# A change to a kernel

A Trainium2 kernel in raw Bass. Each change is traced through the code before it is run; then its result is given, and at the end why.

## The inputs

From the reference program:

~~~python
D_MODEL = 1024
BATCH = 1
SEQ = 512
DEPTH = 2
DEC_BATCH = 8
DEC_SEQ = 8
PAST_LEN = 1024
PAGE_SIZE = 128
D_A = D_MODEL // 2
CONV_W = 3
HD_B = 64
D_B = D_MODEL // 2
H_B = D_B // HD_B
R_W = 64
R_A = 64
R_G = 128
N_SHIFT = 3 * D_B + R_W + R_A + R_G
LNX_EPS = 64e-5
H_C = 4
DH_C = 64
Q_W = 2 * H_C * DH_C
K_W = 2 * H_C * DH_C
D_C = H_C * 2 * DH_C
SUBLN_EPS = 1e-5
Q_BLOCK = 128
N_IN = 3 * D_A + N_SHIFT + Q_W + K_W + D_C + 3 * D_MODEL
D_FF = 2816
NORM_EPS = 1e-6
kernel_name = 'hybrid_conv_rwkv7_diffattn_decoder_step'
~~~

The reference program's inputs, by name, type and shape:

~~~text
x_prompt: float32 [1, 512, 1024]
x_sample: float32 [8, 8, 1024]
cache_k: float32 [2, 80, 128, 8, 64]
cache_v: float32 [2, 80, 128, 4, 128]
state_wkv: float32 [2, 8, 8, 64, 64]
state_shift: float32 [2, 8, 1792]
state_conv: float32 [2, 8, 2, 512]
page_table: int32 [8, 8]
ffn1_norm: float32 [2, 1024]
ffn1_w_gate: float32 [2, 1024, 2816]
ffn1_w_up: float32 [2, 1024, 2816]
ffn1_w_down: float32 [2, 2816, 1024]
mix_norm: float32 [2, 1024]
w_in: float32 [2, 1024, 7936]
conv_w: float32 [2, 3, 512]
tm_mu: float32 [2, 1792]
w_up_w: float32 [2, 64, 512]
w0: float32 [2, 512]
a_up_w: float32 [2, 64, 512]
a0: float32 [2, 512]
g_up_w: float32 [2, 128, 512]
k_k: float32 [2, 512]
k_a: float32 [2, 512]
r_k: float32 [2, 8, 64]
lnx_w: float32 [2, 512]
lnx_b: float32 [2, 512]
lam_q1: float32 [2, 64]
lam_k1: float32 [2, 64]
lam_q2: float32 [2, 64]
lam_k2: float32 [2, 64]
subln_w: float32 [2, 128]
w_branch_a: float32 [2, 512, 1024]
w_branch_b: float32 [2, 512, 1024]
w_branch_c: float32 [2, 512, 1024]
w_out: float32 [2, 1024, 1024]
ffn2_norm: float32 [2, 1024]
ffn2_w_gate: float32 [2, 1024, 2816]
ffn2_w_up: float32 [2, 1024, 2816]
ffn2_w_down: float32 [2, 2816, 1024]
final_norm: float32 [1024]
~~~

## The kernel

This version passes the check below. Parts that the changes do not touch are left out, as marked.

~~~python
import math
from contextlib import ExitStack
import numpy as np
import concourse.bass as bass
from concourse import mybir
F32 = mybir.dt.float32
F32R = mybir.dt.float32r
I32 = mybir.dt.int32
ALU = mybir.AluOpType
ACT = mybir.ActivationFunctionType
AX = mybir.AxisListType
ds = bass.ds
P = 128
L = 2
D = 1024
KD = D // P
# ... lines 17 to 20 left out
TP, NB, TS = 512, 8, 8
NS = NB * TS
NT = TP + NS
NH = NT // 2
DB = 512
CB = DB // P
NSHIFT = 3 * DB + 256
CZ = NSHIFT // P
# ... lines 29 to 34 left out
HC, MAPS = 4, 8
W = 64
NW = NT // W
NEG = -1.0e30
FILL_PROMPT = 12
# ... lines 40 to 81 left out
    first = np.where(tt < TP, tt % W == 0, tt % TS == 0)
# ... lines 83 to 91 left out
class Steps:
    def __init__(self, sem, stage, book, new):
        self.sem, self.stage, self.book, self.new = sem, stage, book, new
        self.n, self.per, self.it, self.start = 0, 0, None, 0
# ... lines 96 to 99 left out
        self.it, self.n = it, self.start
# ... lines 101 to 104 left out
        self.it, self.n = None, self.start + turns * per
    def did(self, ins, name=None):
        ins.then_inc(self.sem, 1)
        self.n += 1
        if name is not None:
            assert self.new.get((self.stage, name), self.n) == self.n, (self.stage, name)
            self.new[(self.stage, name)] = self.n
# ... lines 112 to 118 left out
    def at(self, name):
        return self.credit + self.book.get((self.stage, name), 1)
    def wait(self, eng, name, it=0):
        v = self.credit + self.book.get((self.stage, name), 1)
        per = self.book.get((self.stage, "per"), 0)
        if not isinstance(it, int) or it:
            v = it * per + v
        eng.wait_ge(self.sem, v)
class Weights:
    def __init__(self, core, steps, given):
        self.core = core
        self.A, self.V, self.Q = steps
# ... lines 131 to 148 left out
        count = self.load(j, src)
        self.freed[j] = f"lo{key}"
        self.block(key, self.core.raw_block[j][:, 0:src.shape[1], :], j, count)
    def send(self, sp, upto):
        core = self.core
        for n in range(self.sent, upto):
            j, src, free = self.loads[n]
            if n >= self.given:
                if free is not None:
                    sp.wait_ge(self.V.sem, self.V.at(free))
                sp.dma_start(core.raw_block[j][:, 0:src.shape[1], :], src).then_inc(core.block_in[j], 16)
        self.sent = upto
    def high(self, act):
        n = self.next.get("high", 0)
        if n == len(self.order):
            return
        self.next["high"] = n + 1
        key, tile, j, count, made = self.order[n]
        if j is not None:
            act.wait_ge(self.core.block_in[j], count)
        if made is not None:
            act.wait_ge(self.V.sem, self.V.at(made))
        if n >= 3:
            act.wait_ge(self.Q.sem, self.Q.at(f"used{self.order[n - 3][0]}"))
        out = self.core.slot_hi[n % 3][:, 0:tile.shape[1], :]
        self.A.did(act.activation(out, tile, ACT.Copy), f"hi{key}")
    def low(self, dve):
        n = self.next.get("low", 0)
        if n == len(self.order):
            return
        self.next["low"] = n + 1
        key, tile, j, count, made = self.order[n]
        hi, lo = (t[n % 3][:, 0:tile.shape[1], :] for t in (self.core.slot_hi, self.core.slot_lo))
        dve.wait_ge(self.A.sem, self.A.at(f"hi{key}"))
        self.V.did(dve.tensor_tensor(lo, tile, hi.bitcast(F32), ALU.subtract), f"lo{key}")
# ... lines 184 to 186 left out
class Sevens:
    def __init__(self, core, weights, steps, tag, before):
        self.core, self.weights, self.tag, self.before = core, weights, tag, before
        self.A, self.V, self.Q, self.G = steps
        self.at = {}
# ... lines 192 to 202 left out
        self.at[p] = (n11, n12, n21, n22, j22)
    def block(self, p, name):
        w, core = self.weights, self.core
# ... lines 206 to 234 left out
    def before_it(self, p):
        last = p - 2 if p == self.first + 1 else p - 1
        return last if last >= 0 else None
    def sums_t31(self, dve, p):
        core, V = self.core, self.V
        n11, n12, n21, n22, j22 = self.at[p]
        raw = core.raw_block
        dve.wait_ge(core.block_in[1], n12)
        dve.wait_ge(core.block_in[j22], n22)
# ... lines 244 to 246 left out
        dve.wait_ge(core.block_in[0], n11)
        V.did(dve.tensor_tensor(raw[1][:], raw[1][:], raw[0][:], ALU.subtract), f"t1_{p}")
    def sum_t2(self, dve, p):
        core, V = self.core, self.V
# ... lines 251 to 259 left out
        for _ in range(2):
            self.weights.high(act)
    def vector_first(self, dve):
        for _ in range(2):
            self.weights.low(dve)
    def sum_t4(self, dve, p):
        core, V = self.core, self.V
        dve.wait_ge(core.block_in[2], self.at[p][2])
# ... lines 268 to 270 left out
        core = self.core
# ... lines 272 to 277 left out
        core = self.core
# ... lines 279 to 302 left out
        core, V, tag = self.core, self.V, self.tag
        E, D = core.E[1], core.D[0]
# ... lines 305 to 322 left out
        V, tag = self.V, self.tag
# ... lines 324 to 326 left out
        first = before != "pair"
# ... lines 328 to 343 left out
        core, tag, ahead = self.core, self.tag, lambda: self.weights.high(act)
# ... lines 345 to 362 left out
        core, V, tag, p = self.core, self.V, self.tag, self.first
# ... lines 364 to 415 left out
class FeedForward(Sevens):
    def __init__(self, core, l, which, weights, steps, first, tag, next_tag, before, next_vec, last=False, own_vec=None):
        super().__init__(core, weights, steps, tag, before)
        self.l, self.first, self.next_tag, self.next_vec, self.last = l, first, next_tag, next_vec, last
# ... lines 420 to 428 left out
        rows = lambda n: core.io[which + n].rearrange("l (c p) n -> p (l c) n", p=P)
# ... lines 430 to 447 left out
        self.after = f"ev{tag}1_{KD - 1}"
# ... lines 449 to 456 left out
        V = self.V
# ... lines 458 to 476 left out
        core = self.core
# ... lines 478 to 495 left out
    def high(self, act, h, q):
        p = self.first + h * HF + q
        act.wait_ge(self.V.sem, self.V.at(f"prod_{p}"))
        self.A.did(act.activation(self.a_hi[:, q, :], self.prod[:], ACT.Copy), f"ah_{p}")
    def scalar(self, act, carried):
        core, ahead = self.core, lambda: self.weights.high(act)
# ... lines 502 to 544 left out
        core, c = self.core, ORDER[j]
# ... lines 546 to 556 left out
    def low(self, dve, h, q):
        p = self.first + h * HF + q
        dve.wait_ge(self.A.sem, self.A.at(f"ah_{p}"))
        self.V.did(dve.tensor_tensor(self.a_lo[:, q, :], self.prod[:], self.a_hi[:, q, :].bitcast(F32), ALU.subtract),
                   f"{self.tag}a{h}_{q}")
    def add_down(self, dve, h, j):
        core = self.core
# ... lines 564 to 568 left out
        core, V, ahead = self.core, self.V, lambda: self.weights.low(dve)
# ... lines 570 to 634 left out
        core = self.core
# ... lines 636 to 646 left out
class Project(Sevens):
    def __init__(self, core, l, runs, dest, weights, steps, first, tag, before, spills):
        super().__init__(core, weights, steps, tag, before)
        self.l, self.first, self.dest, self.spills, self.next_tag = l, first, dest, spills, None
# ... lines 651 to 663 left out
    def sync(self, sp):
        core, V = self.core, self.V
        self.weights.send(sp, self.weights.sent + 8)
        sp.wait_ge(V.sem, V.at(f"{self.tag}acc{KD - 1}"))
        sp.dma_start(core.x_d, core.x[:]).then_inc(core.spilled, 16)
        self.weights.send(sp, self.sends)
        last = self.first + self.pairs - 1
        sp.wait_ge(V.sem, V.at(f"loB22_{last}"))
        sp.wait_ge(V.sem, V.at(f"loT1_{last}"))
# ... lines 673 to 676 left out
        sp.wait_ge(core.spilled, 16 * self.spills)
# ... lines 678 to 704 left out
    def vector(self, dve, carried, follow):
        V, ahead = self.V, lambda: self.weights.low(dve)
        r = self.core.rstd
        one, two = (slice(0, NH), slice(NH, NT))
# ... lines 709 to 712 left out
        for p in range(self.first + 1, self.first + self.pairs):
# ... lines 714 to 732 left out
            if later:
                dve.wait_ge(V.sem, V.at(f"c12_{p - 1}"))
                scale(p - 1, 1, slice(0, NT))
# ... lines 736 to 740 left out
        scale(p, 1, slice(0, NT))
    def pool(self, pool, carried):
        pass
class Merge:
    def __init__(self, core, l, y, y_hi, y_lo, m_hi, m_lo, tile, weights, steps, next_tag, next_vec):
        self.core, self.l, self.weights = core, l, weights
        self.y, self.y_hi, self.y_lo, self.m_hi, self.m_lo = y, y_hi, y_lo, m_hi, m_lo
        self.A, self.V, self.Q, self.G = steps
        self.gates = [tile(f"gate{i}", [P, 3, NT]) for i in range(3)]
        self.part, self.acc = tile("part", [P, NT]), tile("acc", [P, NT])
# ... lines 751 to 755 left out
        for n in range(self.branches):
            weights.plain(f"br{n}", wb[n % 3][:, :, n // 3 * P:(n // 3 + 1) * P])
# ... lines 758 to 762 left out
        self.after = f"evm{KD - 2}"
        self.tag = "merge"
    def sync(self, sp):
        core, V = self.core, self.V
        for n in range(self.branches):
            self.weights.send(sp, self.sends[n])
            if n == 6:
                sp.dma_start(core.x[:], core.x_d).then_inc(core.spilled, 16)
        self.weights.send(sp, self.sends[-1])
    def products(self, pe, key, hi, lo, out, first, last, ready):
        pe.wait_ge(self.V.sem, self.V.at(f"lo{key}"))
        w_hi, w_lo = self.weights.pieces(key)
        for c in range(4):
            if ready is not None:
                ready(c)
            for half in range(2):
                t, o = slice(half * NH, half * NH + NH), out[:, half, 0:NH]
                pe.matmul(o, w_hi[:, c, :], hi[:, c, t], start=(first and c == 0), stop=False)
                pe.matmul(o, w_hi[:, c, :], lo[:, c, t], start=False, stop=False)
                mm = pe.matmul(o, w_lo[:, c, :], hi[:, c, t], start=False, stop=(last and c == 3))
        self.Q.did(mm, f"used{key}")
    def tensor(self, pe):
# ... lines 785 to 815 stand in the diff
                A.did(act.activation(self.m_hi[:, c, :], self.acc[:], ACT.Copy), f"mhi{c}")
                if c + 3 < KD:
                    self.gates_for(act, c + 3)
# ... lines 819 to 830 left out
        core, c = self.core, ORDER[j]
        act.wait_ge(self.V.sem, self.V.at(f"evm{j}"))
        core.tail_act(act, j, c, self.A, self.V, self.next_tag, self.next_vec)
        core.part(act, c, self.A, self.next_tag, self.next_vec)
    def gates_for(self, act, c):
# ... lines 836 to 859 stand in the diff
        ahead = lambda: self.weights.low(dve)
        def gated(n):
            c, b = divmod(n, 3)
            out = core.D[n % 2][:, :, 0:NH]
            dve.wait_ge(Q.sem, Q.at(f"usedbr{n}"))
            if b == 0:
# ... lines 866 to 868 left out
                V.did(dve.tensor_tensor(two(self.acc[:]), out, two(self.gates[c % 3][:, b, :]), ALU.mult), f"evb{n}")
# ... lines 870 to 872 left out
            V.did(dve.tensor_tensor(two(self.part[:]), out, two(self.gates[c % 3][:, b, :]), ALU.mult), f"evb{n}")
            dve.wait_ge(V.sem, V.at(f"evb{n}"))
            V.did(dve.tensor_tensor(self.acc[:], self.acc[:], self.part[:], ALU.add), f"ab{c}" if b == 1 else f"acc{c}")
        def rest(n):
# ... lines 877 to 883 stand in the diff
            if j == 0:
                dve.wait_ge(core.spilled, 16)
            xs = two(core.x[:, ORDER[j], :])
            V.did(dve.tensor_tensor(xs, core.D[j % 2][:, :, 0:NH], xs, ALU.add), f"evm{j}")
        for n in range(self.branches):
            if n:
                gated(n - 1)
# ... lines 891 to 898 stand in the diff
                    gated(self.branches - 1)
                ahead()
                if j == b == 0:
# ... lines 902 to 908 left out
                        core.sums_lo(dve, j // 2 - 1, A, V, self.next_tag)
        add_out(KD - 1)
        core.tail_low(dve, ORDER[KD - 1], A, V, self.next_tag, self.next_vec)
# ... lines 912 to 917 stand in the diff
    def __init__(self, nc, ctx, io, book):
        self.nc, self.io, self.book, self.new = nc, io, book, {}
        def sem(name):
            return ctx.enter_context(nc.semaphore(name))
# ... lines 922 to 933 left out
        self.stores = [sem(f"stores{i}") for i in range(2)]
        self.f_loaded = [sem("f_loaded0"), sem("f_loaded1")]
        self.f_hi, self.f_lo, self.f_done, self.f_out = sem("f_hi"), sem("f_lo"), sem("f_done"), sem("f_out")
# ... lines 937 to 946 stand in the diff
        at = BASE
        def fixed(name, shape, dt=F32):
            nonlocal at
            t = self.place(name, shape, at, dt)
# ... lines 951 to 963 left out
        at = BASE + 5120
# ... lines 965 to 968 left out
        self.xw = self.place("x_weighted", [P, KD, NT], at - 2 * KD * 4 * NT)
# ... lines 970 to 973 left out
        self.r0 = at
        half = 4 * 4 * P
        spot = lambda name, i, dt=F32: self.place(name, [P, 4, P], self.ring + i * half, dt)
        self.s_at = self.r0 + 36 * 4 * NT
        s_bytes = 4 * 4 * 4 * NH
        self.raw_block = [spot("block11", 0), spot("block12", 2), spot("block21", 1), spot("block22a", 3),
                          self.place("block22b", [P, 4, P], self.s_at + 2 * s_bytes)]
        assert self.s_at + 2 * s_bytes + half <= LIMIT - 2 * 4 * NT
        self.slot_hi = [spot(f"slot_hi{i}", 4 + 2 * i, F32R) for i in range(3)]
        self.slot_lo = [spot(f"slot_lo{i}", 5 + 2 * i, F32R) for i in range(3)]
        self.t2, self.t3 = spot("sum2", 10), spot("sum3", 11)
        self.s_hi = self.place("s_hi", [P, 4, 4, NH], self.s_at, F32R)
        self.s_lo = self.place("s_lo", [P, 4, 4, NH], self.s_at + s_bytes, F32R)
        self.s_raw = self.place("s_raw", [P, 4, 4, NH], self.s_at + s_bytes)
        self.temps = self.r0 + 22 * 4 * NT
        self.sq, self.acc = (self.place(n, [P, NT], LIMIT - (i + 1) * 4 * NT) for i, n in enumerate(("norm_sq", "norm_acc")))
        self.gates_d = nc.dram_tensor("gates_scratch", (P, 3 * KD, NT), F32).ap()
        self.x_d = nc.dram_tensor("x_scratch", (P, KD, NT), F32).ap()
        self.D = [ctx.enter_context(nc.psum_tensor(f"dense{s}", [P, 2, 512], F32)) for s in range(2)]
        self.E = [ctx.enter_context(nc.psum_tensor(f"extra{s}", [P, 2, 512], F32)) for s in range(2)]
    def place(self, name, shape, offset, dt=F32):
        return self.nc.alloc_sbuf_tensor_at(name, shape, dt, offset=offset)
    def region(self, prefix, at):
        here = [at]
        def tile(name, shape, dt=F32):
            t = self.place(f"{prefix}_{name}", shape, here[0], dt)
            here[0] += (4 * int(np.prod(shape[1:])) + 31) // 32 * 32
            assert here[0] <= LIMIT, (prefix, name, here[0])
            return t
        tile.at = here
        return tile
    def steps(self, sem, stage):
        return Steps(sem, stage, self.book, self.new)
    def barrier(self):
        self.nc.all_engine_barrier(sems_to_clear=self.all_sems)
    def credits(self, pool, steps=()):
        give = [(self.part_lo, 1), (self.w_split, 2), (self.mm_done, 2), (self.evac[0], 1), (self.evac[1], 1)]
        give += [(s.sem, s.credit) for s in steps if s.credit]
# ... lines 1012 to 1017 left out
        for i, (sem, n) in enumerate(sems):
# ... lines 1019 to 1026 left out
    def split_lo(self, dve, k, s, n=KD):
        dve.wait_ge(self.w_hi, 2 * k + s + 1)
        dve.tensor_tensor(self.wlo[s][:, 0:n, :], self.raw[s][:, 0:n, :], self.whi[s][:, 0:n, :].bitcast(F32), ALU.subtract)\
           .then_inc(self.w_split, 1)
    def products(self, pe, k, s, hi, lo, out, bank_use=None, first=True, last=True, ready=None):
        pe.wait_ge(self.w_split, 2 * k + s + 3)
        if bank_use is not None:
            pe.wait_ge(self.evac[bank_use[0]], bank_use[1])
        chunks = hi.shape[1]
        for c in range(chunks):
            if ready is not None:
                ready(c)
            w_hi, w_lo = self.whi[s][:, c, :], self.wlo[s][:, c, :]
            for half in range(2):
                t = slice(half * NH, (half + 1) * NH)
                o = out[:, half, 0:NH]
                pe.matmul(o, w_hi, hi[:, c, t], start=(first and c == 0), stop=False)
                pe.matmul(o, w_hi, lo[:, c, t], start=False, stop=False)
                mm = pe.matmul(o, w_lo, hi[:, c, t], start=False, stop=(last and c == chunks - 1))
        mm.then_inc(self.mm_done, 1)
# ... lines 1047 to 1055 left out
    def fill_lo(self, dve, k):
        dve.wait_ge(self.f_hi, k + 1)
        dve.tensor_tensor(self.wlo[k % 2][:], self.raw[k % 2][:], self.whi[k % 2][:].bitcast(F32), ALU.subtract)\
           .then_inc(self.f_lo, 1)
    def fill_products(self, pe, units):
        for k in range(units):
            pe.wait_ge(self.f_lo, k + 1)
            if k:
                pe.wait_ge(self.f_out, k)
            for c in range(KD):
                w_hi, w_lo = self.whi[k % 2][:, c, :], self.wlo[k % 2][:, c, :]
                for half in range(2):
                    t = slice(half * NH, (half + 1) * NH)
# ... lines 1069 to 1075 left out
    def fill_out(self, dve, k, stage):
        dve.wait_ge(self.f_done, k + 1)
        if k >= 2:
# ... lines 1079 to 1096 stand in the diff
        k0 = 0
        for n, (pairs, unroll, finish, enter, *written) in enumerate(segments):
            last = n == len(segments) - 1
            turns = pairs // unroll - last
# ... lines 1101 to 1114 left out
            if last:
# ... lines 1116 to 1121 left out
    def sums(self, pool, q, A, G, tag):
# ... lines 1123 to 1126 left out
        G.did(pool.tensor_tensor(s(2), s(0), s(2), ALU.subtract), f"{tag}s3{q}")
        pool.wait_ge(G.sem, G.at(f"{tag}s3{q}"))
        G.did(pool.tensor_tensor(s(0), s(0), s(3), ALU.subtract), f"{tag}s2{q}")
# ... lines 1130 to 1134 left out
    def sums_lo(self, dve, q, A, V, tag):
        dve.wait_ge(A.sem, A.at(f"{tag}shi{q}"))
        V.did(dve.tensor_tensor(self.s_lo[:, :, q, :], self.s_raw[:, :, q, :], self.s_hi[:, :, q, :].bitcast(F32), ALU.subtract), f"{tag}slo{q}")
    def tail_act(self, act, j, c, A, V, tag, vec, plain=False):
# ... lines 1139 to 1144 left out
        act.wait_ge(V.sem, V.at(f"{tag}acc{j - 1}" if j else f"{tag}zero"))
        A.did(act.activation(self.sq[:], one(self.x), ACT.Square), f"{tag}sq{j}")
    def tail_low(self, dve, c, A, V, tag, vec):
        one = lambda t: t[:, c, :]
        dve.wait_ge(A.sem, A.at(f"{tag}hi{c}"))
        V.did(dve.scalar_tensor_tensor(one(self.h_lo), one(self.x), vec[:, c:c + 1], one(self.h_hi).bitcast(F32),
                                       ALU.mult, ALU.subtract), f"{tag}lo{c}")
    def tail_acc(self, dve, j, A, V, tag):
        dve.wait_ge(A.sem, A.at(f"{tag}sq{j}"))
        dve.wait_ge(V.sem, V.at(f"{tag}acc{j - 1}" if j else f"{tag}zero"))
        V.did(dve.tensor_tensor(self.acc[:], self.acc[:], self.sq[:], ALU.add), f"{tag}acc{j}")
    def stat_pe(self, pe, tag, V, Q):
        if tag != "given":
            pe.wait_ge(V.sem, V.at(f"{tag}acc{KD - 1}"))
        for half in range(2):
            mm = pe.matmul(self.E[0][:, half, 0:NH], self.ones[:], self.acc[:, half * NH:(half + 1) * NH],
# ... lines 1161 to 1167 left out
    def stat_dve(self, dve, tag, next_tag, A, V, Q, half):
# ... lines 1169 to 1171 left out
        if half == 0 and next_tag is not None:
            dve.wait_ge(Q.sem, Q.at(f"{tag}stat"))
            V.did(dve.memset(self.acc[:], 0.0), f"{next_tag}zero")
    def dense(self, name, make, given=0):
        nc = self.nc
        steps = A, V, Q, G = self.stage_steps(name)
        weights = Weights(self, (A, V, Q), given)
# ... lines 1179 to 1203 left out
    def setup(self):
        nc, io, ev = self.nc, self.io, self.evac
        tile = self.region("setup", self.r0)
        rows = [tile(f"rows{l}", [P, P]) for l in range(L)]
# ... lines 1208 to 1211 left out
        A, V, Q, G = self.stage_steps("setup")
# ... lines 1213 to 1227 left out
        with nc.Block() as block:
# ... lines 1229 to 1235 left out
            def vectors_in(eng, l):
                for n, (r, c) in VEC.items():
                    eng.dma_start(rows[l][r:r + c, :], views[n][l * c:(l + 1) * c, :]).then_inc(vectors, 16)
# ... lines 1239 to 1278 left out
            def _(act):
                vectors_in(act, 0)
                act.dma_start(rows[L - 1][NVEC:NVEC + KD, :], io["final_norm"].rearrange("(c p) -> c p", p=P)).then_inc(vectors, 16)
# ... lines 1282 to 1329 left out
    def stage_steps(self, stage, turns=False):
# ... lines 1331 to 1335 left out
    def early_pages(self):
        KB = 4 * NT
        at = [a for lo, hi in ((12, 24), (32, 36))
              for a in range(self.r0 + lo * KB, self.r0 + hi * KB - 4 * DB + 1, 4 * DB)]
        assert len(at) >= 2 * NPG
        return at
    def prompt_attention(self, l, proj, y, vtok, tile):
        nc, io = self.nc, self.io
        A, V, Q, G = self.stage_steps("prompt")
# ... lines 1345 to 1359 left out
        last = ring("last", [P, CB, 2 + NB * 2])
        rows_out = small("rows_out", [2 + NB * 2, DB])
        assert ring.at[0] <= self.x_at + 4 * KD * NT
        stage = [small(f"stage{i}", [P, NT]) for i in range(2)]
        assert small.at[0] <= self.r0 + 8 * 4 * NT
        fills = FILL_PROMPT
# ... lines 1366 to 1379 left out
        def evac_kv(eng, w):
            for n, (b, w_) in enumerate(kv):
# ... lines 1382 to 1385 left out
                dst = (ktok, vtok)[w][0:m, b, :]
# ... lines 1387 to 1394 left out
        with nc.Block() as block:
            @block.sync
            def _(sp):
                sp.dma_start(rows_in[:], io["state_conv"].rearrange("l b j n -> (l b j) n")[ds(l * (2 * NB), 2 * NB), :])\
                  .then_inc(states, 16)
                queue = self.fill_queue(sp, l, 0, fills, stage)
# ... lines 1401 to 1411 left out
                for k in range(fills):
                    if k == fills - 1:
# ... lines 1414 to 1416 left out
                        sp.dma_start(io["conv_sample"].rearrange("l b j n -> (l b j) n")[ds(l * (2 * NB), 2 * NB), :],
                                     rows_out[2:2 + 2 * NB, :]).then_inc(conv_out, 16)
# ... lines 1419 to 1626 left out
    def sample_attention(self, l, proj, y, vtok, tile):
        nc, io = self.nc, self.io
        A, V, Q, G = self.stage_steps("sample")
        KB, n_at = 4 * NT, HC * TS
# ... lines 1631 to 1637 left out
        at = tile("at", [P, (NPG + 1) * HC * TS])
        rows = tile("rows", [P, P])
# ... lines 1640 to 1653 left out
        with nc.Block() as block:
# ... lines 1655 to 1694 left out
            def _(pe):
# ... lines 1696 to 1722 left out
                def back(b):
                    A.wait(pe, f"rows{b}")
# ... lines 1725 to 1869 left out
    def project_shifted(self, l, z, last, tile):
        nc, io, ev = self.nc, self.io, self.evac
        A, V, Q, G = self.stage_steps("z")
        rows_in, state = tile("rows_in", [NB, NSHIFT]), tile("state", [P, CZ, NB])
        diff = [tile(f"diff{i}", [P, NT]) for i in range(2)]
        win = io["w_in"].rearrange("l (c p) n -> p (l c) n", p=P)
        pairs, mu0 = CZ // 2, VEC["tm_mu"][0]
        with nc.Block() as block:
# ... lines 1878 to 1894 left out
            def _(pe):
                self.products(pe, 0, 0, self.h_hi, self.h_lo, self.D[0], (0, 1))
                pe.wait_ge(self.loads[0], 16)
                for c in range(CZ):
# ... lines 1899 to 1901 left out
                self.products(pe, 0, 1, self.h_hi, self.h_lo, self.D[1], (1, 1))
                with pe.Fori(0, pairs - 1) as k:
                    for s in range(2):
                        self.products(pe, k + 1, s, self.h_hi, self.h_lo, self.D[s], (s, k + 2))
            @block.scalar
            def _(act):
                Q.wait(act, "state")
                A.did(act.activation(state[:].rearrange("p c b -> p (c b)"), self.E[0][:, 0, 0:CZ * NB], ACT.Copy), "state")
                self.chase(act, lambda k, s: self.split_hi(act, k, s), [(pairs, 1, lambda k, j, _, s: None, None)])
            @block.vector
            def _(dve):
                def shift(k, j, _, s):
# ... lines 1914 to 1924 left out
                    step(dve.tensor_copy(last[:, ds(c, 1), 0:1], z[:, ds(c, 1), TP - 1:TP]))
                    step(dve.tensor_copy(last[:, ds(c, 1), 1:], z[:, ds(c, 1), TP + TS - 1:NT:TS]))
                    step(dve.tensor_tensor(d[:, 1:TP], zc[:, 0:TP - 1], zc[:, 1:TP], ALU.subtract))
                    step(dve.tensor_scalar(d[:, 0:1], zc[:, 0:1], -1.0, None, ALU.mult))
                    step(dve.tensor_tensor(dsm[:, :, 1:TS], zs[:, :, 0:TS - 1], zs[:, :, 1:TS], ALU.subtract))
                    step(dve.tensor_tensor(dsm[:, :, 0:1], state[:, ds(c, 1), :].rearrange("p a (b o) -> p (a b) o", o=1),
                                           zs[:, :, 0:1], ALU.subtract))
                    dve.wait_ge(self.dve_turns, done(6))
                    dve.scalar_tensor_tensor(zc, d[:], self.vec[:, ds(c + mu0, 1)], zc, ALU.mult, ALU.add)\
# ... lines 1934 to 1940 stand in the diff
        E, D = self.E, self.D
        ring = tile
        NG, GW = 3, 3
# ... lines 1944 to 1946 left out
        over = self.region("rwkv_over", temps)
# ... lines 1948 to 1951 left out
        Bb, Kb, Vb = (tile(n, [P, NW, W]) for n in ("Bb", "Kb", "Vb"))
# ... lines 1953 to 1965 left out
        stage = [tile(f"stage{i}", [P, NT]) for i in range(2)]
        first, fills, per = FILL_PROMPT, 3 * KD - FILL_PROMPT, (3 * KD - FILL_PROMPT) // CB
        assert per == 3
        low, glow = z[:, 3 * CB, :], z[:, 3 * CB + 1, :]
        tables, wload, sload = self.loads[0:3]
        store = self.stores[0]
        two = lambda t: t.rearrange("p (a t) -> p a t", a=2)
        win = lambda t, r=slice(0, P): t[r, :].rearrange("p (w s) -> p w s", w=NW)
        cmul = -math.exp(-0.5)
        heads = (slice(0, 64), slice(64, P))
        tok_bank = lambda w, r=slice(0, P): D[0][r, w % 2, 0:3 * W]
        gram_bank = lambda w, r=slice(0, P): E[w % 2][r, 0, 0:4 * W]
        grp = lambda g: slice(g * GW, (g + 1) * GW)
        inv_bank = lambda g, r=slice(0, P): (E[0][r, 1, 0:GW * W], E[1][r, 1, 0:GW * W], D[0][r, 1, 0:GW * W])[g]
# ... lines 1980 to 1983 left out
        def low_rank(eng, p, i):
            dst, n = ((wa[0:64, 0, :], "w_up_w"), (wa[64:128, 1, :], "a_up_w"), (gup[:], "g_up_w"))[i]
            eng.dma_start(dst, win_(n, p)).then_inc(wload, 16)
        with nc.Block() as block:
            @block.sync
            def _(sp):
                G.wait(sp, "wa")
                for i in range(3):
                    low_rank(sp, 0, i)
# ... lines 1993 to 1999 stand in the diff
                for s, n in enumerate("ab"):
                    rows = io[f"w_branch_{n}"].rearrange("l (c p) n -> p (l c) n", p=P)
                    sp.dma_start(self.raw_block[s][:], rows[:, ds(l * CB, CB), 0:P]).then_inc(self.w_loaded[s], 16)
# ... lines 2003 to 2009 stand in the diff
                for c in range(CZ):
                    tr = pe.transpose(row_banks[c // 4][0:1 + NB, c % 4 * P:(c % 4 + 1) * P], last[:, c, :], self.ident[:])
                Q.did(tr, "rows")
                A.wait(pe, "rows")
                fill = self.fill_products(pe, fills)
# ... lines 2015 to 2017 left out
                for p in range(CB):
# ... lines 2019 to 2027 left out
                    spread(D[0], wa[:, 0, :], low, "w")
                    spread(E[1], wa[:, 1, :], low, "a")
# ... lines 2030 to 2039 left out
                    for w in range(NW):
                        if w >= 2:
                            Vt.wait(pe, f"gm{w - 2}", p)
                        for i, b in ((1, Kb), (0, Bb)):
# ... lines 2044 to 2052 left out
                        for i, b in enumerate((Bb, Kb, Vb)):
# ... lines 2054 to 2161 left out
            def _(act):
                act.preload_act_table_set("sigmoid_and_others")
                act.activation(z[0:64, 3 * CB, :], z[0:64, 3 * CB, :], ACT.Tanh)
                A.did(act.activation(z[:, 3 * CB + 1, :], z[:, 3 * CB + 1, :], ACT.Sigmoid), "low")
                Q.wait(act, "rows")
                for i, bank in enumerate(row_banks):
                    n = min(512, NSHIFT - i * 512)
                    row = act.activation(rows_out[:, i * 512:i * 512 + n], bank[0:1 + NB, 0:n], ACT.Copy)
                A.did(row, "rows")
                A.own(act)
                act.dma_start(io["shift_prompt"].rearrange("l b n -> (l b) n")[ds(l, 1), :], rows_out[0:1, :])\
                   .then_inc(rows_store, 16)
                act.dma_start(io["shift_sample"].rearrange("l b n -> (l b) n")[ds(l * NB, NB), :], rows_out[1:1 + NB, :])\
# ... lines 2175 to 2179 left out
                def next_hi(k):
                    if 1 <= k < fills - 1:
                        self.fill_hi(act, k + 1)
                for p in range(CB):
# ... lines 2184 to 2221 left out
                    for w in range(NW - 1):
# ... lines 2223 to 2230 left out
                        elif w in (1, 2):
                            if w == 1:
                                At.own(act)
                            r, hf = heads[w - 1], w - 1
                            act.dma_start(Bb[r, 0:NB, :], st[ds(p * 2 + hf, 1), :, ds(l * NB, NB), :]
# ... lines 2236 to 2241 stand in the diff
                    At.own(act)
                    At.did(act.activation(so[:], E[0][:, 1, 0:W], ACT.Copy), "final")
                    At.own(act)
                    for r, hf in zip(heads, range(2)):
                        act.dma_start(po_d[ds(l * (2 * CB) + p * 2 + hf, 1), :, :].rearrange("a v k -> (a v) k"), so[r, :])\
                           .then_inc(store, 16)
# ... lines 2248 to 2270 left out
                    At.did(act.activation(Bb[:, 0:NB, :].rearrange("p b n -> p (b n)"), E[1][:, 1, :], ACT.Copy), "finals")
                    At.own(act)
                    so_d = io["wkv_sample"].rearrange("l b h v k -> h v (l b) k")
# ... lines 2274 to 2280 stand in the diff
                dve.wait_ge(tables, 80)
                ka0 = VEC["k_a"][0]
                V.own(dve)
                V.did(dve.tensor_scalar(omka[:], self.vec[:, ka0:ka0 + CB], -1.0, 1.0, ALU.mult, ALU.add), "omka")
                for k in range(2):
                    self.fill_lo(dve, k)
                V.own(dve)
# ... lines 2288 to 2293 stand in the diff
                    zr = lambda i, r=slice(0, P): z[r, ds(p + i * CB, 1), :].rearrange("p a t -> p (a t)")
                    Qt.wait(dve, "ss", p)
                    Vt.own(dve)
# ... lines 2297 to 2303 left out
                    Vt.did(dve.tensor_tensor(lw[:], cum[:], lw[:], ALU.subtract), "before")
# ... lines 2305 to 2319 left out
                    dve.wait_ge(store, p * 64 + 64)
                    Vt.did(dve.tensor_tensor(Bb[:], win(a), win(pinv), ALU.mult), "operands")
# ... lines 2322 to 2337 left out
                    for j in range(1, 6):
# ... lines 2339 to 2346 left out
                        if j == 1:
                            self.fill_out(dve, p * per, stage)
                        elif j == 2:
                            next_lo(p * per)
                    for w in range(NW - 1):
# ... lines 2352 to 2357 left out
                        Vt.own(dve)
                        Vt.did(dve.scalar_tensor_tensor(S[(w + 1) % 2][:], E[0][:, 0, 0:W], pin[:, e:e + 1], SP[:],
                                                        ALU.mult, ALU.add), f"s{w + 1}")
# ... lines 2361 to 2366 stand in the diff
                    Vt.own(dve)
                    Vt.did(dve.tensor_copy(Us[:], E[0][:, 0, 0:W]), f"us{w}")
                    Vt.own(dve)
                    bm = bmask[:].unsqueeze(2).to_broadcast([P, NB, W])
                    dve.tensor_tensor(Bb[:, 0:NB, :], Us[:].unsqueeze(1).to_broadcast([P, NB, W]), bm, ALU.mult)
# ... lines 2372 to 2397 left out
                    self.fill_out(dve, p * per + 2, stage)
                Vt.end(CB)
            @block.gpsimd
            def _(pool):
                self.credits(pool, (At, Vt, Qt, Gt))
                self.given(pool, [(self.f_loaded[i], 16) for i in range(2)])
                pool.memset(self.junk[:, 14:15], 0.0).then_inc(store, 64)
                G.own(pool)
                G.did(pool.memset(wa[:], 0.0), "wa")
                for p in range(CB):
                    Gt.loop(p)
                    v0 = lambda n: self.vec[:, ds(p + VEC[n][0], 1)]
                    zr = lambda i, r=slice(0, P): z[r, ds(p + i * CB, 1), :].rearrange("p a t -> p (a t)")
# ... lines 2411 to 2444 left out
    def finish(self):
        nc, io = self.nc, self.io
        tile = self.region("final", self.r0)
        A, V, Q, G = self.stage_steps("final")
        out, rs = tile("out", [P, TP // P + 1, D]), tile("rs", [P, 8])
        nblk = TP // P + 1
        full, rest = (slice(0, P), slice(0, nblk - 1)), (slice(0, NS), slice(nblk - 1, nblk))
        with nc.Block() as block:
            @block.tensor
            def _(pe):
                for b in range(nblk):
                    m = P if b < nblk - 1 else NS
                    mm = pe.matmul(self.E[0][0:m, 0, b:b + 1], self.acc[:, b * P:b * P + m], self.ones[:, 0:1],
# ... lines 2458 to 2502 left out
    def build(self):
        nc = self.nc
        KB = 4 * NT
        y = self.place("y", [P, 12, NT], self.r0)
        proj = self.place("proj", [P, 24, NT], self.r0 + 12 * KB)
        z = self.place("z", [P, CZ, NT], self.r0 + 12 * KB)
# ... lines 2509 to 2521 stand in the diff
        def first_dense(weights, steps):
            ffn = FeedForward(self, 0, "ffn1", weights, steps, 0, "given", "p0", None, norm_of("mix", 0),
                              own_vec=norm_of("ffn1", 0))
            return [ffn, project(0, weights, steps, KF, ffn.after, 1)]
        def middle_dense(weights, steps):
            m = merge(0, weights, steps)
            f2 = FeedForward(self, 0, "ffn2", weights, steps, 0, "f0", "g1", m.after, norm_of("ffn1", 1))
            f1 = FeedForward(self, 1, "ffn1", weights, steps, KF, "g1", "p1", f2.after, norm_of("mix", 1))
            return [m, f2, f1, project(1, weights, steps, 2 * KF, f1.after, 2)]
        def last_dense(weights, steps):
            m = merge(1, weights, steps)
            return [m, FeedForward(self, 1, "ffn2", weights, steps, 0, "f1", "end", m.after,
                                   self.vec_all[:, L - 1, NVEC:NVEC + KD], last=True)]
        self.barrier()
        self.dense("dense0", first_dense, given=4)
        for l in range(L):
# ... lines 2538 to 2540 left out
            tile = self.region("attn", self.r0 + 36 * KB)
# ... lines 2542 to 2544 left out
            self.barrier()
            self.sample_attention(l, proj, y, vtok, self.region("sample", after))
# ... lines 2547 to 2553 stand in the diff
        self.finish()
def program(make_nc, io_of):
    book = {}
    for _ in range(2):
# ... lines 2558 to 2576 left out
def kernel(**inputs):
# ... lines 2578 to 2581 left out
    def io_of(nc):
        io = {n: nc.dram_tensor(f"in_{n}_dram", a.shape, mybir.dt.from_np(a.dtype), kind="ExternalInput").ap()
              for n, a in arrays.items()}
        io.update({n: nc.dram_tensor(f"out_{n}_dram", shape, F32, kind="ExternalOutput").ap() for n, shape in _OUTS})
# ... lines 2586 to 2589 left out
~~~

## The check

Each version is built for the chip and then run in the instruction-level simulator with its race detector on. The run must end, and the outputs must be finite and agree with the reference within bounds. A version can fail by a data race, a semaphore race, a deadlock, NaN or inf, wrong values, a read of memory that it has not written, or a refusal by the build. The simulator fills memory that was never written with NaN and refuses most reads of bytes that still belong to an earlier tile.

## Change 1, to the kernel above

~~~diff
--- before.py
+++ after.py
@@ -785,31 +785,28 @@
         core, V = self.core, self.V
         for n in range(self.branches):
             b = n % 3
-            r = slice(b * CB, (b + 1) * CB)
             if n >= 2:
                 pe.wait_ge(V.sem, V.at(f"evb{n - 2}"))
-            self.products(pe, f"br{n}", self.y_hi[:, r, :], self.y_lo[:, r, :], core.D[n % 2], True, True,
-                          (lambda i, b=b: pe.wait_ge(V.sem, V.at(f"ylo{b * CB + i}"))) if n < 3 else None)
+            self.products(pe, f"br{n}", self.y_hi[b], self.y_lo[b], core.D[n % 2], True, True,
+                          (lambda i, b=b: pe.wait_ge(V.sem, V.at(f"ylo{b * CB + i}"))) if n in (1, 2) else None)
         for j in range(KD):
             pe.wait_ge(V.sem, V.at(f"evb{self.branches - 2 + j}" if j < 2 else f"evm{j - 2}"))
             for b in range(2):
                 r = slice(4 * b, 4 * b + 4)
-                self.products(pe, f"out{j}_{b}", self.m_hi[:, r, :], self.m_lo[:, r, :], core.D[j % 2], b == 0, b == 1,
+                self.products(pe, f"out{j}_{b}", self.m_hi[:, r, :], self.m_lo[b], core.D[j % 2], b == 0, b == 1,
                               (lambda i, b=b: pe.wait_ge(V.sem, V.at(f"mlo{4 * b + i}"))) if j == 0 else None)
     def scalar(self, act, carried):
         core, A, V = self.core, self.A, self.V
         ahead = lambda: self.weights.high(act)
-        def round_y(b):
-            for c in range(b * CB, (b + 1) * CB):
-                A.did(act.activation(self.y_hi[:, c, :], self.y[:, c, :], ACT.Copy), f"yhi{c}")
         def open_gates(c):
-            act.wait_ge(core.gates_in[c % 3], 16 * (c // 3) + 16)
+            if c < 3:
+                act.wait_ge(core.first_gates[c], 16)
+            else:
+                act.wait_ge(core.gates_in[c % 3], 16 * (c // 3))
             A.did(act.activation(self.gates[c % 3][:], self.gates[c % 3][:], ACT.Sigmoid), f"open{c}")
         open_gates(0)
         for n in range(self.branches):
             ahead()
-            if n == 0:
-                round_y(2)
             if n % 3 == 2:
                 c = n // 3
                 act.wait_ge(V.sem, V.at(f"acc{c}"))
@@ -836,24 +833,31 @@
         core = self.core
         rows = core.gates_d.rearrange("p (b c) t -> p b c t", b=3)
         act.dma_start(self.gates[c % 3][:], rows[:, :, c, :]).then_inc(core.gates_in[c % 3], 16)
+    def first_gates(self, pool):
+        rows = self.core.gates_d.rearrange("p (b c) t -> p b c t", b=3)
+        for c in range(3):
+            pool.dma_start(self.gates[c][:], rows[:, :, c, :]).then_inc(self.core.first_gates[c], 16)
     def scalar_first(self, act):
-        for c in range(3):
-            self.gates_for(act, c)
+        for _ in range(2):
+            self.weights.high(act)
+        for i in range(CB):
+            if i == 0:
+                act.wait_ge(self.core.late, 48 * (self.l + 1))
+            self.A.did(act.activation(self.y_hi[1][:, i, :], self.y[:, CB + i, :], ACT.Copy), f"yhi{CB + i}")
         act.preload_act_table_set("sigmoid_and_others")
-        for b in range(2):
-            self.weights.high(act)
-            for c in range(b * CB, (b + 1) * CB):
-                self.A.did(act.activation(self.y_hi[:, c, :], self.y[:, c, :], ACT.Copy), f"yhi{c}")
-    def rest_y(self, dve, b):
-        for c in range(b * CB, (b + 1) * CB):
-            dve.wait_ge(self.A.sem, self.A.at(f"yhi{c}"))
-            self.V.did(dve.tensor_tensor(self.y_lo[:, c, :], self.y[:, c, :], self.y_hi[:, c, :].bitcast(F32), ALU.subtract),
-                       f"ylo{c}")
+    def rest_y(self, dve, b, i):
+        if b == 1:
+            dve.wait_ge(self.A.sem, self.A.at(f"yhi{CB + i}"))
+        self.V.did(dve.tensor_tensor(self.y_lo[b][:, i, :], self.y[:, b * CB + i, :], self.y_hi[b][:, i, :].bitcast(F32),
+                                     ALU.subtract), f"ylo{b * CB + i}")
     def vector_first(self, dve):
+        self.weights.low(dve)
         self.V.did(dve.memset(self.core.acc[:], 0.0), f"{self.next_tag}zero")
-        for b in range(2):
-            self.weights.low(dve)
-            self.rest_y(dve, b)
+        self.weights.low(dve)
+        dve.wait_ge(self.core.late, 48 * (self.l + 1))
+        for b in (1, 2):
+            for i in range(CB):
+                self.rest_y(dve, b, i)
     def vector(self, dve, carried, follow):
         core, A, V, Q = self.core, self.A, self.V, self.Q
         two = lambda t: t.rearrange("p (a t) -> p a t", a=2)
@@ -877,7 +881,7 @@
             c, b = divmod(n, 3)
             if b == 2:
                 dve.wait_ge(A.sem, A.at(f"mhi{c}"))
-                V.did(dve.tensor_tensor(self.m_lo[:, c, :], self.acc[:], self.m_hi[:, c, :].bitcast(F32), ALU.subtract),
+                V.did(dve.tensor_tensor(self.m_lo[c // 4][:, c % 4, :], self.acc[:], self.m_hi[:, c, :].bitcast(F32), ALU.subtract),
                       f"mlo{c}")
         def add_out(j):
             dve.wait_ge(Q.sem, Q.at(f"usedout{j}_1"))
@@ -891,8 +895,6 @@
             ahead()
             if n:
                 rest(n - 1)
-            else:
-                self.rest_y(dve, 2)
         for j in range(KD):
             for b in range(2):
                 if j == b == 0:
@@ -912,6 +914,7 @@
         ahead()
         core.tail_acc(dve, KD - 1, A, V, self.next_tag)
     def pool(self, pool, carried):
+        self.first_gates(pool)
         for q in range(4):
             self.core.sums(pool, q, self.A, self.G, self.next_tag)
 class Core:
@@ -937,10 +940,12 @@
         self.f_stored = [sem("f_stored0"), sem("f_stored1")]
         self.block_in = [sem(f"block_in{j}") for j in range(5)]
         self.spilled, self.gates_in = sem("spilled"), [sem(f"gates_in{i}") for i in range(3)]
+        self.first_gates = [sem(f"first_gates{i}") for i in range(3)]
         every = [self.w_hi, self.w_split, self.mm_done, self.part_hi, self.part_lo, self.pe_steps, self.act_steps,
                  self.dve_steps, self.pool_steps, self.pe_turns, self.act_turns, self.dve_turns, self.pool_turns,
                  *self.w_loaded, *self.evac, *self.loads, *self.stores, *self.f_loaded, self.f_hi, self.f_lo, self.f_done,
-                 self.f_out, *self.f_stored, self.spilled, *self.gates_in, *self.block_in]
+                 self.f_out, *self.f_stored, self.spilled, *self.gates_in, *self.first_gates, *self.block_in]
+        self.late = sem("late")
         nums = sorted(s.num for s in every)
         assert nums == list(range(nums[0], nums[0] + len(nums)))
         self.all_sems = range(nums[0], nums[-1] + 1)
@@ -1079,18 +1084,18 @@
             dve.wait_ge(self.f_stored[k % 2], 16 * (k // 2))
         two = lambda t: t.rearrange("p (a t) -> p a t", a=2)
         dve.tensor_tensor(two(stage[k % 2][:]), self.D[1][:, :, 0:NH], two(self.rstd[:]), ALU.mult).then_inc(self.f_out, 1)
-    def fill_store(self, sp, k, stage, dst):
+    def fill_store(self, sp, k, stage, dst, late=False):
         sp.wait_ge(self.f_out, k + 1)
-        sp.dma_start(dst, stage[k % 2][:]).then_inc(self.f_stored[k % 2], 16)
-    def fill_queue(self, sp, l, first, units, stage):
+        sp.dma_start(dst, stage[k % 2][:]).then_inc(self.late if late else self.f_stored[k % 2], 16)
+    def fill_queue(self, sp, l, first, units, stage, late=False):
         src = lambda k: self.gate_tile(l, first + k)
         for k in range(units):
             if k + 2 < units:
                 self.fill_load(sp, k + 2, src(k + 2))
-            self.fill_store(sp, k, stage, self.gates_d[:, first + k, :])
+            self.fill_store(sp, k, stage, self.gates_d[:, first + k, :], late and k == units - 1)
             yield
         for i in range(2):
-            sp.wait_ge(self.f_stored[i], 16 * ((units + 1 - i) // 2))
+            sp.wait_ge(self.f_stored[i], 16 * ((units - late + 1 - i) // 2))
         yield
     @staticmethod
     def chase(eng, split, segments):
@@ -1934,7 +1939,7 @@
                        .then_inc(self.pool_turns, 1)
                 A.wait(dve, "state")
                 self.chase(dve, lambda k, s: self.split_lo(dve, k, s), [(pairs, 1, shift, None)])
-    def recurrence(self, l, z, y, last, rows_out, tile):
+    def recurrence(self, l, z, y, y_hi, y_lo, last, rows_out, tile):
         nc, io = self.nc, self.io
         A, V, Q, G = self.stage_steps("rwkv")
         At, Vt, Qt, Gt = self.stage_steps("rwkv", True)
@@ -1993,7 +1998,7 @@
                 for n, t in (("carry", carry[:]), ("batch_mask", bmask[:]), ("level_mask", lev[:].rearrange("p j n -> p (j n)")),
                              ("gram_mask", gmask[:].rearrange("p j n -> p (j n)")), ("eye", eye[:])):
                     sp.dma_start(t, io[n]).then_inc(tables, 16)
-                queue = self.fill_queue(sp, l, first, fills, stage)
+                queue = self.fill_queue(sp, l, first, fills, stage, late=True)
                 for _ in range(fills):
                     next(queue)
                 sp.wait_ge(self.f_lo, fills)
@@ -2003,7 +2008,7 @@
                 next(queue)
                 for s in range(2):
                     sp.wait_ge(self.w_loaded[s], 16)
-                sp.wait_ge(store, 64 * CB + 64)
+                sp.wait_ge(store, 64 * CB + 32)
                 sp.wait_ge(rows_store, 32)
             @block.tensor
             def _(pe):
@@ -2236,6 +2241,10 @@
                                           .rearrange("a v b k -> (a v) b k")).then_inc(sload, 16)
                         elif w in (3, 4, 5) and p + 1 < CB:
                             low_rank(act, p + 1, w - 3)
+                        if 3 <= w < 3 + CB and p == CB - 1:
+                            for b in (0, 2):
+                                c = b * CB + w - 3
+                                A.did(act.activation(y_hi[b][:, w - 3, :], y[:, c, :], ACT.Copy), f"yhi{c}")
                     w = NW - 1
                     Qt.wait(act, "final", p)
                     act.wait_ge(store, p * 64 + 64)
@@ -2274,7 +2283,7 @@
                     for hf in range(2):
                         r = slice(64 * hf, 64 * hf + 64)
                         act.dma_start(so_d[ds(p * 2 + hf, 1), :, ds(l * NB, NB), :].rearrange("a v b k -> (a v) b k"),
-                                      Bb[r, 0:NB, :]).then_inc(store, 16)
+                                      Bb[r, 0:NB, :]).then_inc(self.late if p == CB - 1 else store, 16)
                 At.end(CB)
             @block.vector
             def _(dve):
@@ -2288,6 +2297,9 @@
                 def next_lo(k):
                     if 1 <= k < fills - 1:
                         self.fill_lo(dve, k + 1)
+                def rest_a(c):
+                    A.wait(dve, f"yhi{c}")
+                    V.did(dve.tensor_tensor(y_lo[0][:, c, :], y[:, c, :], y_hi[0][:, c, :].bitcast(F32), ALU.subtract), f"ylo{c}")
                 for p in range(CB):
                     Vt.loop(p)
                     v0 = lambda n: self.vec[:, ds(p + VEC[n][0], 1)]
@@ -2361,6 +2373,8 @@
                         Qt.wait(dve, f"y{w}", p)
                         if w == 1:
                             next_lo(p * per + 1)
+                        if w >= 4 and p == CB - 1:
+                            rest_a(w - 4)
                     self.fill_out(dve, p * per + 1, stage)
                     w = NW - 1
                     Qt.wait(dve, f"u{w}", p)
@@ -2509,13 +2523,14 @@
         tile = self.region("last", self.r0 + 4 * KB)
         last, rows_out = tile("last", [P, CZ, 1 + NB]), tile("rows_out", [1 + NB, NSHIFT])
         m_hi = self.place("m_hi", [P, KD, NT], self.r0, F32R)
-        m_lo = self.place("m_lo", [P, KD, NT], self.r0 + KD * KB, F32R)
-        y_hi = self.place("y_hi", [P, 12, NT], self.r0 + 16 * KB, F32R)
-        y_lo = self.place("y_lo", [P, 12, NT], self.r0 + 28 * KB, F32R)
+        spot = lambda name, at: self.place(name, [P, CB, NT], self.r0 + at * KB, F32R)
+        m_lo = [spot("m_lo_a", 8), spot("m_lo_b", 26)]
+        y_hi = [spot("y_hi_a", 12), spot("y_hi_b", 30), spot("y_hi_c", 20)]
+        y_lo = [spot("y_lo_a", 16), spot("y_lo_b", 34), spot("y_lo_c", 38)]
         self.setup()
         norm_of = lambda which, l: self.vec_all[:, l, VEC[which + "_norm"][0]:VEC[which + "_norm"][0] + KD]
         def merge(l, weights, steps):
-            return Merge(self, l, y, y_hi, y_lo, m_hi, m_lo, self.region("merge", self.r0 + 40 * KB), weights, steps,
+            return Merge(self, l, y, y_hi, y_lo, m_hi, m_lo, self.region("merge", self.r0 + 42 * KB), weights, steps,
                          f"f{l}", norm_of("ffn2", l))
         def project(l, weights, steps, first, before, spills):
             return Project(self, l, [(0, 12), (COL_Q, 12)], proj, weights, steps, first, f"p{l}", before, spills)
@@ -2547,7 +2562,7 @@
             self.barrier()
             self.project_shifted(l, z, last, self.region("z", self.r0 + (12 + CZ) * KB))
             self.barrier()
-            self.recurrence(l, z, y, last, rows_out, self.region("rwkv", self.r0 + (12 + CZ) * KB))
+            self.recurrence(l, z, y, y_hi, y_lo, last, rows_out, self.region("rwkv", self.r0 + (12 + CZ) * KB))
             self.barrier()
             self.dense(f"dense{l + 1}", (middle_dense, last_dense)[l], given=2)
         self.barrier()
~~~

### Trace

1. Hunks in order.
 - Merge.tensor: `y_hi[b]`, `y_lo[b]` and `m_lo[b]` become separate four-chunk tensors, and the ylo wait stays for n in (1, 2) only.
 - Merge.scalar: `round_y` goes; `open_gates` waits on `first_gates` or `gates_in`.
 - New `first_gates`: three pool DMAs. `gates_for` now serves only c >= 3.
 - `scalar_first`, `rest_y`, `vector_first`: rounding of branch 1 and remainders of branches 1 and 2, after a wait on `late`.
 - `rest`: new m_lo indexing. In `vector`, the remainder at n == 0 goes.
 - Core: semaphores `first_gates` and `late`.
 - `fill_store`, `fill_queue`: the last store goes to `late`.
 - recurrence: final store count, y_hi for branches 0 and 2, y_lo for branch 0, last Bb stores to `late`.
 - build: new places, and the merge region moves from 40 to 42 KB units.

2. Semaphore allocation. `first_gates` is created after `gates_in` and is in `every`; `late` is created after the list and is not in it. The assertion `nums == list(range(...))` covers only `every`, whose numbers stay consecutive. So `late` survives each barrier, which fits a cumulative `48 * (self.l + 1)`.

3. Count of `late`. Per layer, `late and k == units - 1` gives one 16, and the Bb stores at p = 3 give two 16s for hf = 0, 1. That is 48, then 96. Both waits ask for the entire sum, so no partial completion can satisfy them. The Trainium skill's DMA page says only the full count means that all data has landed, and the full count is what is asked.

4. Remaining counts. fills is 24 - 12 = 12. Stores 0, 2, ..., 10 give f_stored[0] = 96, and stores 1, ..., 9 give f_stored[1] = 80. The drain asks 16*((12-1+1)//2) = 96 and 16*((12-1+1-1)//2) = 80. `fill_out` at k = 11 asks 16*5 = 80, which is also supplied. `store` receives 64 from the memset, 64 for each of three p, then 32 at p = 3: 288. The wait is 64*4 + 32 = 288. ACT at p = 3 waits 256, which is 64 + 3*64. All agree.

5. Gate counts. c = 0, 1, 2 wait 16 on their own `first_gates` semaphore. c = 3 waits gates_in[0] >= 16, supplied by the first `gates_for(3)`; c = 6 waits 32, the second; c = 7 waits 32 on gates_in[1], after loads 4 and 7. The reload of slot c % 3 still follows `acc{c}`. The pool method calls `self.first_gates(pool)` on Merge and uses the Core list of the same name, which are different objects. GpSimd may issue a plain DMA.

6. Is the last gate row read before it is stored? Unit 11 stores row 12 + 11 = 23, which is b = 2, c = 7. The pool loads read c = 0, 1, 2 only: rows 0..2, 8..10, 16..18. Row 23 is read by `gates_for(act, 7)`, issued on ACT after `scalar_first` waited for `late`. That closes the DRAM order.

7. Map in units of 4*NT = 2304 bytes: y 0..12, z 12..26, rwkv from 26; m_hi 0..8, m_lo_a 8..12, y_hi_a 12..16, y_lo_a 16..20, y_hi_c 20..24, m_lo_b 26..30, y_hi_b 30..34, y_lo_b 34..38, y_lo_c 38..42, gates 42..51, part 51..52, acc 52..53. No two of the merge tensors overlap, apart from m over y as before.

8. m over y. m_hi chunk 0 is written after `acc0`. DVE reaches acc0 only after all of `vector_first`, so every rest_y read is over; ACT's own reads of y chunks 4..7 are over too, since `rest_y` of branch 1 waits for yhi4..yhi7. m_lo_a chunk c lies on y chunk 8 + c, last read by the DVE remainder of branch 2, earlier in the same V count. Closed.

9. Merge over the rwkv area. Bb and stage may still be leaving by DMA after the barrier. ACT waits for `late` before y_hi_b; DVE waits before y_lo_b, y_lo_c, and therefore before part, acc and m_lo_b. The pool writes gates at 42..51 with no such wait. Does stage[1] or Bb lie at 42 or higher? The tile lines around `Bb, Kb, Vb` and `stage` are left out, so neither offset can be formed. This stays open.

10. Does acc at 52..53 hit a fixed place? s_at is 36 and s_bytes is 4*4*4*288 = 18432 = 8 units, so block22b starts at 52, and acc shares its bytes. It is a Sevens block slot; the merge's choice of j is left out. `self.after = f"evm{KD - 2}"` is handed to FeedForward as `before`, and evm6 comes after all mlo, hence after acc's last read. Whether slot 4's load uses it is left out. Does acc reach norm_acc? The old assertion gives LIMIT - 2 units >= 52 units + 2048 bytes; acc ends at 52 units + 2304 bytes. The 256 bytes depend on LIMIT and r0, whose lines are left out.

11. New writes over z at p = 3. ACT at w = 3..6 writes z chunks 0..3 and 8..11; DVE at w = 4..7 writes chunks 4..7. From `zr`, chunk p + i*CB belongs to head pair p, so chunks of pairs 0..2 are old, while chunks 3 and 11 fall at w = 6 and chunk 7 at w = 7. Are these still read for pair 3? The printed operand builds on DVE such as `Bb` from `a` and `pinv` come before the w loop, and the operands of DVE's printed `scalar_tensor_tensor` in that loop are E, pin, SP and S. Any bonus read is in left-out lines. Chunks 12 and 13 (`low`, `glow`) at 24..26 are untouched.

12. Can the new DVE wait deadlock? DVE at w = 4 waits yhi0, which ACT issues at w = 3; the last is w = 7 on yhi3 from ACT w = 6. ACT runs one window ahead of the request, so no printed cycle appears. A and V are separate from At and Vt, so the per-p name assertion is unaffected. y_lo for c = 0..3 is complete since w reaches 7.

13. Readers in the merge. PE n = 0 needs y_hi[0] and y_lo[0], both produced before the barrier. n = 1 waits ylo4..7 and n = 2 waits ylo8..11, produced in `vector_first`. Branch 2's missing yhi wait is covered by the barrier. DVE lows 0 and 1 need only ACT highs 0 and 1, issued first. No stall.

14. s_hi at 36..44 and s_lo at 44..52 are written by `sums_hi` and `sums_lo` after x chunks, which need out products and thus all branch products and gates finished. m_lo_b at 26..30 lies outside them.

15. Weighing. Every count, order and printed lifetime closes. The riskiest new access is the pool's gate load without `late`; no printed line puts an outgoing tile there. Next are z chunks 3, 7 and 11 and the 256 bytes beside norm_acc. If one of these is wrong, a data race is the likeliest form. The forecast is a pass, with that reserve; the accesses that do overlap outgoing tiles are closed by `dve.wait_ge(self.core.late, 48 * (self.l + 1))` and its ACT twin.

Verdict before the run: it passes the check (chance of passing: 64 in 100).

### Result

The version failed with a semaphore race.

~~~text
SemaphoreRace: Pool (I-52591) drains, which waits for semaphore $141 first_gates0 to reach 32, the software DGE's count for the DMAs it queued on it, but the semaphore is at 16 after being decremented or cleared without a dma_reset: on hardware Pool is still waiting (dma_reset the semaphore before clearing it).
~~~

## Trying a fix

Pool drains at I-52591 and waits for $141 first_gates0 to reach 32. That number is the software DGE's running count, while the semaphore itself is at 16. `first_gates(self, pool)` queues one Pool DMA of 16 on each semaphore in each merge, so two merges make 32. `*self.first_gates` in `every` puts the semaphores into `all_sems`, which `barrier` clears. The first merge's 16 is wiped and the second leaves 16, but the count stays. The addition to `every` set this off, together with a wait written for a cleared semaphore; trace step 2 exempted only `late`. A repair must keep value and count equal: leave the three outside the cleared range and wait for 16 per merge so far. A `dma_reset` before each clear would also do, but no printed line shows its use. `late` is fed from SP and ACT and is never cleared. No other printed Pool DMA exists.

~~~diff
--- before.py
+++ after.py
@@ -801,5 +801,5 @@
         def open_gates(c):
             if c < 3:
-                act.wait_ge(core.first_gates[c], 16)
+                act.wait_ge(core.first_gates[c], 16 * (self.l + 1))
             else:
                 act.wait_ge(core.gates_in[c % 3], 16 * (c // 3))
@@ -945,5 +945,5 @@
                  self.dve_steps, self.pool_steps, self.pe_turns, self.act_turns, self.dve_turns, self.pool_turns,
                  *self.w_loaded, *self.evac, *self.loads, *self.stores, *self.f_loaded, self.f_hi, self.f_lo, self.f_done,
-                 self.f_out, *self.f_stored, self.spilled, *self.gates_in, *self.first_gates, *self.block_in]
+                 self.f_out, *self.f_stored, self.spilled, *self.gates_in, *self.block_in]
         self.late = sem("late")
         nums = sorted(s.num for s in every)
~~~

Uncleared, each semaphore reads 16 and then 32, equal to the software DGE's count, and ACT waits for 16 and 32. The layer 1 increments follow the layer 0 wait through barriers. `first_gates` is created between `gates_in` and `late`, so the numbers in `every` stay consecutive and its range ends before them. What remains is a hidden second fault: Pool's gate loads without a wait on `late`, or the left-out tile offsets. A pass is likely. Chance of passing: 82 in 100.

The patched version passed the check.

The run confirms that count and value now agree over both merges; the patched version was not run on a chip. The patch cures the fault: the barriers no longer clear the three semaphores, and each merge waits for its own 16. The try named the wait for 16 as part of what set the fault off. It was not: the wait fitted a cleared semaphore, and it had to change only because the patch takes the clear away. Keeping value and count equal is also not the only repair, since loads issued from ACT or SP would leave no software DGE count. It keeps the early Pool loads whole and adds no order. It gives up only the barrier's reset, so both waits rely on a zero start, as `late` does.

## Why change 1 failed

The deciding rule comes from the checker's message: a semaphore on which the software DGE counts its DMAs needs a dma_reset before it is cleared between uses, that is, if Pool DMAs are to raise it again. The Trainium skill's DMA page supplies the other half: DMAs issued from GpSimd are SWDGE, and those from SP or ACT are HWDGE.

Before the change, `scalar_first` issued these loads on ACT with `gates_in`, so clearing that semaphore left no software DGE count behind. The message says that Pool would still be waiting on hardware, so a chip would hang; that rests on the message alone.

The trace in hindsight. Step 5 stopped short. Its counts hold with the barrier's clear, and its sentence "GpSimd may issue a plain DMA" is true, but it did not ask what the software DGE counts over the two merges. Step 2 had the facts in hand, noting that `first_gates` is in `every`, but followed only `late` across the barriers.

`sems_to_clear=self.all_sems`, the merge in both `middle_dense` and `last_dense`, and `pool.dma_start` as the only DMA in the printed Pool code would have raised the question. The checker's rule, which the trace did not have, settles it.

Step 15 is false where it says that every count closes, and its forecast of a pass fell with that: the software DGE's count over the two merges does not agree with the cleared semaphore. It also dropped step 10's open point about slot 4 from its reserves. The data race that it held likeliest, should one of its reserves be wrong, is not what the message reports. Step 9's doubt was a fair one to leave open. The patched version still loads the first gates from Pool without a wait on `late`, and the check raised no race there; the offsets that would explain this remain in left-out lines.

To carry over. When a change moves a DMA to the Pool queue, check whether its completion semaphore is cleared between uses, and whether a dma_reset goes with the clear. Compare the count over all passes with the value after the last clear.
